# A change to a kernel

A Trainium2 kernel in raw Bass. Each change is traced through the code before it is run; then its result is given, and at the end why.

## The inputs

From the reference program:

~~~python
D_MODEL = 1024
BATCH = 1
SEQ = 1024
DEPTH = 1
GRID_W = 64
D_CONV = 512
CONV_WIDTH = 31
N_HEADS = 8
HEAD_DIM = 64
D_ATTN = N_HEADS * HEAD_DIM
WIN_H_MAX = 8
WIN_W = 16
N_EXPERTS = 64
TOP_K = 8
N_GROUPS = 8
TOPK_GROUPS = 4
D_EXPERT = 256
D_SHARED = 256
ROUTE_SCALE = 2.5
DISPATCH_BLOCK = 128
EPS = 1e-6
SPLITS = (D_CONV, 2 * D_CONV, 2 * D_CONV + D_ATTN, 2 * D_CONV + 2 * D_ATTN,
          2 * D_CONV + 3 * D_ATTN, 2 * D_CONV + 3 * D_ATTN + D_MODEL)
D_IN = 2 * D_CONV + 3 * D_ATTN + 2 * D_MODEL
kernel_name = 'hybrid_conformer_natten_moe_block'
_drawn_inputs = setup_inputs
def setup_inputs(seed: int = 0) -> dict:
    key = jax.random.key(seed)
    ks = jax.random.split(key, 24)
    L = DEPTH
    f32 = jnp.float32
    def nrm(k, shape, scale):
        return jax.random.normal(k, shape, f32) * scale
    return {
        'x': nrm(ks[0], (BATCH, SEQ, D_MODEL), 1.0),
        'norm_mix_g': 1.0 + nrm(ks[1], (L, D_MODEL), 0.02),
        'w_in': nrm(ks[2], (L, D_MODEL, D_IN), D_MODEL ** -0.5),
        'q_norm_g': 1.0 + nrm(ks[3], (L, HEAD_DIM), 0.02),
        'k_norm_g': 1.0 + nrm(ks[4], (L, HEAD_DIM), 0.02),
        'rpb': nrm(ks[5], (L, N_HEADS, 2 * WIN_H_MAX - 1, 2 * WIN_W - 1), 0.5),
        'conv_dw_w': nrm(ks[6], (L, CONV_WIDTH, 1, D_CONV), CONV_WIDTH ** -0.5),
        'conv_dw_b': nrm(ks[7], (L, D_CONV), 0.02),
        'conv_ln_g': 1.0 + nrm(ks[8], (L, D_CONV), 0.02),
        'conv_ln_b': nrm(ks[9], (L, D_CONV), 0.02),
        'w_conv_out': nrm(ks[10], (L, D_CONV, D_MODEL), D_CONV ** -0.5),
        'w_attn_out': nrm(ks[11], (L, D_ATTN, D_MODEL), D_ATTN ** -0.5),
        'w_o': nrm(ks[12], (L, D_MODEL, D_MODEL), D_MODEL ** -0.5),
        'norm_ffn_g': 1.0 + nrm(ks[13], (L, D_MODEL), 0.02),
        'w_router': nrm(ks[14], (L, D_MODEL, N_EXPERTS), D_MODEL ** -0.5),
        'router_bias': nrm(ks[15], (L, N_EXPERTS), 0.01),
        'w_exp_gate': nrm(ks[16], (L, N_EXPERTS, D_MODEL, D_EXPERT), D_MODEL ** -0.5),
        'w_exp_up': nrm(ks[17], (L, N_EXPERTS, D_MODEL, D_EXPERT), D_MODEL ** -0.5),
        'w_exp_down': nrm(ks[18], (L, N_EXPERTS, D_EXPERT, D_MODEL), D_EXPERT ** -0.5),
        'w_sh_gate': nrm(ks[19], (L, D_MODEL, D_SHARED), D_MODEL ** -0.5),
        'w_sh_up': nrm(ks[20], (L, D_MODEL, D_SHARED), D_MODEL ** -0.5),
        'w_sh_down': nrm(ks[21], (L, D_SHARED, D_MODEL), D_SHARED ** -0.5),
    }
def setup_inputs(seed=0):
    import zlib
    import numpy as np
    out = dict(_drawn_inputs(seed))
    spreads = {}
    factors = {'q_norm_g': 2.783, 'k_norm_g': 2.877}
    for name, (base, spread) in spreads.items():
        noise = np.random.default_rng([zlib.crc32(name.encode()), seed]).standard_normal(out[name].shape)
        drawn = base * np.exp(spread * noise) if base else spread * noise
        out[name] = __import__('jax').numpy.asarray(drawn.astype(out[name].dtype))
    for name, factor in factors.items():
        out[name] = (out[name] * factor).astype(out[name].dtype)
    return out
~~~

## The kernel

This version passes the check below. Parts that the changes do not touch are left out, as marked.

~~~python
from contextlib import ExitStack, nullcontext
import numpy as np
import concourse.bass as bass
from concourse import mybir
P = 128
T = 1024
D = 1024
NT = T // P
KD = D // P
D_CONV = 512
NC = D_CONV // P
TAPS = 31
PAD = TAPS // 2
CPAD = T + 2 * PAD
HEADS = 8
HD = 64
D_ATTN = HEADS * HD
PAIRS = HEADS // 2
GRID_W = 64
ROWS = T // GRID_W
WIN_H = 8
WIN_W = 16
WKEYS = WIN_H * GRID_W
RELH = 2 * WIN_H - 1
RELW = 2 * WIN_W - 1
RPB_PAD = 64
EXP = 64
GROUPS = 8
PER_GROUP = EXP // GROUPS
TOP_K = 8
F = 256
KF = F // P
WEXP = (2 * KD * F) + KF * D
MAXBLK = T * TOP_K // P + EXP
NBUF = 4
ROUTE_SCALE = 2.5
EPS = 1e-6
BIG = 65536.0
NEG = -1e30
ALU = mybir.AluOpType
ACT = mybir.ActivationFunctionType
F32 = mybir.dt.float32
I32 = mybir.dt.int32
BF16 = mybir.dt.bfloat16
SLOTC = 6
AX = mybir.AxisListType.X
C_ID, C_TRI, C_ONE, C_IOTA, C_MASK, C_ROW, C_EPS, C_PID, C_EMPTY, C_BASE = 0, 128, 256, 384, 512, 576, 584, 585, 586, 587
C_END = C_BASE + MAXBLK + 4
S_DW, S_DB, S_LG, S_LB, S_QG, S_KG, S_END = 0, NC * TAPS, NC * TAPS + 4, NC * TAPS + 8, NC * TAPS + 12, NC * TAPS + 13, NC * TAPS + 14
def build(nc, x, w_in, w_conv_out, w_attn_out, w_o, w_router, w_gate, w_up, w_down,
          w_sh_gate, w_sh_up, w_sh_down, mix_g, ffn_g, router_bias, rpb_rev, small, consts, out):
    with ExitStack() as ctx:
        def sb(name, cols, dt=F32):
            return ctx.enter_context(nc.sbuf_tensor(name, [P, cols], dt))
        def sem(name):
            return ctx.enter_context(nc.semaphore(name))
        h2_rows = nc.dram_tensor("h2_rows", [T, D], F32).ap()
        arena = sb("arena", 24704)
        qT = arena[:, 0:4096].rearrange("p (a t) -> p a t", a=PAIRS)
        kT = arena[:, 4096:8192].rearrange("p (a t) -> p a t", a=PAIRS)
        x_first = arena[:, 0:8192].rearrange("p (t d) -> p t d", t=NT)
# ... lines 62 to 66 left out
        conv_u = arena[:, 20608:24704].rearrange("p (c t) -> p c t", c=NC)
        rpb_raw = arena[:, 20608:20608 + PAIRS * RELH * GRID_W]
        h2T = arena[:, 16384:24576].rearrange("p (k t) -> p k t", k=KD)
        hx = sb("hx", 8192)
        hT = hx[:, :].rearrange("p (k t) -> p k t", k=KD)
        x2 = hx[:, :].rearrange("p (t d) -> p t d", t=NT)
        bias_t = sb("bias_t", PAIRS * RELH * GRID_W)
        biasT = bias_t[:, :].rearrange("p (a r c) -> p a r c", a=PAIRS, r=RELH)
        slot_key = bias_t[:, 0:512]
# ... lines 76 to 78 left out
        end_i = bias_t[:, 1352:1416].bitcast(I32)
# ... lines 80 to 84 left out
        hsT2 = [bias_t[:, 2048 + F * i:2048 + F * (i + 1)] for i in range(2)]
        silu2 = [bias_t[:, 2560 + F * i:2560 + F * (i + 1)] for i in range(2)]
        rt = bias_t[:, 3072:3328]
        wring = sb("wring", 8192)
        wchunk = [wring[:, 4096 * i:4096 * (i + 1)] for i in range(2)]
        onehot = [bias_t[:, o:o + NT * P // 2].bitcast(BF16).rearrange("p (t j) -> p t j", t=NT) for o in (512, 3328)]
        y_sb = [wring[:, 2048 + 1024 * i:2048 + 1024 * (i + 1)] for i in range(2)]
        wr_sb = wring[:, 4096 + 2048:4096 + 2048 + 512].rearrange("p (k e) -> p k e", k=KD)
        wshd_sb = wring[:, 4096:4096 + 2048].rearrange("p (k n) -> p k n", k=KF)
        wshgu_sb = wring[:, 0:4096].rearrange("p (g k f) -> p g k f", g=2, k=KD)
        xr_t = sb("xr_t", 2048)
        hr_t = sb("hr_t", 2048)
        xr = [xr_t[:, D * i:D * (i + 1)] for i in range(2)]
        hr = [hr_t[:, D * i:D * (i + 1)] for i in range(2)]
# ... lines 99 to 113 left out
        ps = [ctx.enter_context(nc.psum_tensor(f"ps{i}", [P, 512], F32)) for i in range(8)]
        s = {n: sem(n) for n in """const_in small_in row_in rpb_in x_in0 x_in1 x0_in x1_in x2_in x3_in x4_in x5_in x6_in x7_in w_in0 w_in1 wo_in vo_in misc_in
# ... lines 116 to 121 left out
            xo_done x2_ready h2_out h2_T h2T_evA h2T_evD r_done scores_ready
            sh_done shs_ready shh_ready shT_done shT_ev shd_done acc_ready
            rt_step sel_ready sum_ready cum_done blk_done tab_ready
            oh_step oh_ready idx_done idx_step xg_in0 xg_in1 xT_done xT_evA xT_evD gu_done silu_ready hs_ready
            hsT_done hsT_ev y_done y_evA y_evD y_out to_ready wl0 wl1 w_ready acc_out row_parts weight_ready weight_parts""".split()}
        def gchunk(slot, part, m):
            c = wchunk[slot]
            c = c[:, 0:2 * KD * P].rearrange("p (k n) -> p k n", k=KD) if part == "gate" else c[:, 2 * KD * P:2 * (KD + NC) * P].rearrange("p (k n) -> p k n", k=NC)
            return c[:, :, P * (m % 2):P * (m % 2) + P]
# ... lines 131 to 138 left out
        NPLAIN = len(plain)
        wload = [0, 0]
        chunk_at = []
        for i in range(NPLAIN + KD):
# ... lines 143 to 145 left out
            chunk_at.append((slot, wload[slot]))
        def chunk_used(eng, i):
            if i < NPLAIN:
                name, n = (("ag_done", NC), ("ag_done", 2 * NC), ("qk_done", NT), ("qk_done", 2 * NT), ("v_done", NT))[i]
            else:
                name, n = "m_done", 4 * (i - NPLAIN + 1)
            eng.wait_ge(s[name], n)
        def chunk_here(eng, i):
            eng.wait_ge(s[f"w_in{chunk_at[i][0]}"], chunk_at[i][1])
        def arena_w(e4, part):
            base = e4 * WEXP
            if part == "gu":
                return arena[:, bass.ds(base, 2 * KD * F)].rearrange("p (g k f) -> p g k f", g=2, k=KD)
            return arena[:, bass.ds(base + 2 * KD * F, KF * D)].rearrange("p (k n) -> p k n", k=KF)
        AG_STEPS = [(0, 0), (1, 0), (0, 1), (1, 1), (2, 0), (2, 1), (3, 0), (3, 1)]
        LN_STEP = 10
        scores = [rt[:, EXP * i:EXP * (i + 1)] for i in range(2)]
# ... lines 163 to 184 left out
        def load_plain(sp, i):
            slot = chunk_at[i][0]
            c = wchunk[slot].rearrange("p (k n) -> p k n", k=KD)
            at = 0
            for c0, n in plain[i]:
                sp.dma_start(c[:, :, at:at + n], w_in_k[:, :, c0:c0 + n]).then_inc(s[f"w_in{slot}"], 16)
                at += n
        def load_gates(sp, g):
            i = NPLAIN + g
            chunk_used(sp, i - 2)
            slot = chunk_at[i][0]
            c = wchunk[slot]
            c0 = 2 * P * (g % 4)
            gate0, w_k = ((GB0, ao_k), (GA0, co_k))[g // 4]
            sp.dma_start(c[:, 0:2 * KD * P].rearrange("p (k n) -> p k n", k=KD), w_in_k[:, :, gate0 + c0:gate0 + c0 + 2 * P]).then_inc(s[f"w_in{slot}"], 16)
            sp.dma_start(c[:, 2 * KD * P:2 * (KD + NC) * P].rearrange("p (k n) -> p k n", k=NC), w_k[:, :, c0:c0 + 2 * P]).then_inc(s[f"w_in{slot}"], 16)
        def load_expert(sp, e, buf, par):
            gu = arena_w(buf, "gu")
            for g, w in ((0, w_gate), (1, w_up)):
                sp.dma_start(gu[:, g].rearrange("p k f -> p (k f)"), w[bass.ds(e, 1)].rearrange("e (p k) f -> p (e k f)", k=KD)
                             ).then_inc(s[f"wl{par}"], 16)
            sp.dma_start(arena_w(buf, "dn").rearrange("p k n -> p (k n)"), w_down[bass.ds(e, 1)].rearrange("e (p k) n -> p (e k n)", k=KF)
                         ).then_inc(s[f"wl{par}"], 16)
        def expert_here(sp, e, par):
            if isinstance(e, int):
                v = 48 * (e // 2 + 1)
            else:
                v = 24 * e + (48 if par == 0 else 24)
            sp.wait_ge(s[f"wl{par}"], v)
            sp.sem_inc(s["w_ready"], 1)
        def query_block(pool, r, a):
            for hh in range(2):
                pr = slice(64 * hh, 64 * hh + 64)
                pool.tensor_copy(qblk[a % 2][pr, 64 * hh:64 * hh + 64], qT[pr, a, bass.ds(r * GRID_W, GRID_W)]
                                 ).then_inc(s["qblk_ready"], 1)
        def gather(pool, b, u, last_token):
            if isinstance(b, int):
                pool.wait_ge(s["idx_step"], 3 * b + 3)
                if b >= 2:
                    pool.wait_ge(s["xT_done"], b - 1)
            else:
                steps, turned = pool.to_reg(3 * b + 3), pool.to_reg(b - 1)
                pool.wait_ge(s["h2_out"], 16 * NT)
                pool.wait_ge(s["idx_step"], steps)
                pool.wait_ge(s["xT_done"], turned)
            pool.indirect_dma_start(hr[u % 2], None, h2_rows, bass.IndirectOffsetOnAxis(ap=idx_i[:, u:u + 1], axis=0),
                                    bounds_check=last_token, oob_is_err=False).then_inc(s[f"xg_in{u % 2}"], 16)
        def expert_of(eng, b):
            return eng.value_load(blk_i[0:1, bass.ds(b, 1)], min_val=0, max_val=EXP - 1)
        def window(r):
            if isinstance(r, int):
                return min(max(r - WIN_H // 2, 0), ROWS - WIN_H)
            first = (r > WIN_H // 2) * (r - WIN_H // 2) - (r > ROWS - WIN_H // 2) * (r - (ROWS - WIN_H // 2))
            return first.with_bounds(min_val=0, max_val=ROWS - WIN_H)
        def value_tile(r0):
            return (r0 % 2) * NT + r0 // 2
        def key_start(pe, r):
            return window(r) * GRID_W if isinstance(r, int) else pe.snap(window(r) * GRID_W)
        def value_start(pe, r):
            if isinstance(r, int):
                return value_tile(window(r)) * D_ATTN
            return pe.snap(value_tile(pe.snap(window(r))) * D_ATTN)
        def all_rows(eng, row):
            row(0, first=True)
            with eng.Fori(0, (ROWS - 2) // 2) as q:
                row(q * 2 + 1)
                row(q * 2 + 2)
            row(ROWS - 1, last=True)
        def score(pe, it, a, k0):
            pe.wait_ge(s["qblk_ready"], 2 * it + 2)
            mm = pe.matmul(ps[a][:, :], qblk[a % 2][:, :], kT[:, a, bass.ds(k0, WKEYS)], start=True, stop=True)
            mm.then_inc(s["s_done"], 1)
        def turn_p(pe, it, a):
            pe.wait_ge(s["p_ready"], it + 3)
            pe.wait_ge(s["pT_ev"], it + 1)
            for j in range(4):
                mm = pe.transpose(ps[4 + a % 2][:, P * j:P * j + P], half[4 + a % 2][:, P * j:P * j + P], ident)
            mm.then_inc(s["pT_done"], 1)
        def values(pe, it, a, v0):
            pe.wait_ge(s["pT_ev"], it + 3)
            pe.wait_ge(s["o_ev"], it + 4)
            for j in range(4):
                mm = pe.matmul(ps[6][:, 0:P], half[6 + a % 2][:, P * j:P * j + P],
                               arena[:, bass.ds(v0 + (8192 + j * D_ATTN + a * P), P)], start=(j == 0), stop=(j == 3))
            mm.then_inc(s["o_done"], 1)
        def turn_o(pe, it, a):
            pe.wait_ge(s["o_ev"], it + 5)
            pe.wait_ge(s["oT_ev"], 2 * it + 2)
            pe.transpose(ps[7][:, 0:P], osb[a % 2][:, :], ident).then_inc(s["oT_done"], 1)
        def slots(pe, b, par, e):
            pe.wait_ge(s["oh_ready"], b + 1)
            if not (isinstance(b, int) and b == 0):
                pe.wait_ge(s["idx_step"], 3 * b)
            for t in range(NT):
                mm = pe.matmul(ps[6][:, 256:256 + SLOTC], onehot[par][:, t, :], slot_tab[:, bass.ds(SLOTC * e + SLOTC * EXP * t, SLOTC)],
                               start=(t == 0), stop=(t == NT - 1))
            mm.then_inc(s["idx_done"], 1)
        def turn_x(pe, b, par):
            pe.wait_ge(s[f"xg_in{par}"], 8 * b + (16 if par == 0 else 8))
            if not (isinstance(b, int) and b == 0):
                pe.wait_ge(s["xT_evA"], b)
                pe.wait_ge(s["xT_evD"], b)
            for k in range(KD):
                mm = pe.transpose(ps[k // 4][:, P * (k % 4):P * (k % 4) + P], hr[par][:, k * P:(k + 1) * P], ident)
            mm.then_inc(s["xT_done"], 1)
        def gate_up(pe, b, par, e):
            pe.wait_ge(s["w_ready"], e + 1)
            pe.wait_ge(s["xT_evA"], b + 1)
            pe.wait_ge(s["xT_evD"], b + 1)
            if not (isinstance(b, int) and b == 0):
                pe.wait_ge(s["hs_ready"], b)
            for k in range(KD):
                mm = pe.matmul(ps[2 + par][:, :], xr[par][:, k * P:(k + 1) * P], gu_cols(e, k), start=(k == 0), stop=(k == KD - 1))
            mm.then_inc(s["gu_done"], 1)
        def turn_h(pe, b, par):
            pe.wait_ge(s["hs_ready"], b + 2)
            pe.wait_ge(s["hsT_ev"], b + 1)
            for k in range(KF):
                mm = pe.transpose(ps[7][:, P * k:P * k + P], hs2[par][:, P * k:P * k + P], ident)
            mm.then_inc(s["hsT_done"], 1)
        def down(pe, b, par, e):
            pe.wait_ge(s["hsT_ev"], b + 2)
            pe.wait_ge(s["y_evA"], b + 1)
            pe.wait_ge(s["y_evD"], b + 1)
            for n in range(2):
                for k in range(KF):
                    mm = pe.matmul(ps[4 + n][:, :], hsT2[par][:, P * k:P * k + P], dn_cols(e, k, n), start=(k == 0), stop=(k == KF - 1))
            mm.then_inc(s["y_done"], 1)
        def gu_cols(e, k):
            buf = (e % NBUF) * WEXP
            return arena[:, bass.ds(buf + k * F, KD * F + F)].rearrange("p (a f) -> p a f", f=F)[:, ::KD, :]
        def dn_cols(e, k, n):
            return arena[:, bass.ds((e % NBUF) * WEXP + (2 * KD * F + k * D + 512 * n), 512)]
        def rms_act(act, count, t, src):
            act.activation(hr[t % 2], src, ACT.Square, accum_out=st[:, t:t + 1]).then_inc(s["ssq_ready"], 1)
            act.wait_ge(s["ssq_ready"], count + 1)
            act.activation(st[:, 8 + t:9 + t], st[:, t:t + 1], ACT.Sqrt, bias=eps, scale=1.0 / D).then_inc(s["rms_ready"], 1)
        def hT_act(act, t):
            act.wait_ge(s["h_T"], t + 1)
            act.activation(hT[:, 0:4, P * t:P * t + P], ps[2 * (t % 2)][:, :].rearrange("p (k t) -> p k t", k=4), ACT.Copy).then_inc(s["hT_evA"], 1)
        def copy_pT(act, it, a):
            act.wait_ge(s["pT_done"], it + 3)
            act.wait_ge(s["o_done"], it + 1)
            act.activation(half[6 + a % 2], ps[4 + a % 2][:, :], ACT.Copy).then_inc(s["pT_ev"], 1)
        def copy_xT_act(act, b, par):
            act.wait_ge(s["xT_done"], b + 1)
            if not (isinstance(b, int) and b == 0):
                act.wait_ge(s["gu_done"], b)
            act.activation(xr[par][:, 0:512], ps[0][:, :], ACT.Copy).then_inc(s["xT_evA"], 1)
        def copy_hT(act, b, par):
            act.wait_ge(s["hsT_done"], b + 2)
            act.activation(hsT2[par], ps[7][:, 0:F], ACT.Copy).then_inc(s["hsT_ev"], 1)
        def store_acc(act, j):
            act.wait_ge(s["acc_ready"], 2 * (j + 1))
            act.dma_start(out_t[j], x2[:, j, :]).then_inc(s["acc_out"], 16)
        def all_blocks(eng, nblk, body):
            for u in range(4):
                body(u, u)
            with eng.Fori(1, MAXBLK // 4) as q:
                with eng.If(nblk > q * 4):
                    for u in range(4):
                        body(q * 4 + u, u)
        def silu_act(act, b, par):
            act.wait_ge(s["gu_done"], b + 2)
            if not (isinstance(b, int) and b == 0):
                act.wait_ge(s["hs_ready"], b)
            act.activation(silu2[par], ps[2 + par][:, 0:F], ACT.Silu).then_inc(s["silu_ready"], 1)
# ... lines 352 to 369 left out
        def tap_start(i):
            return min(3 * min(i, 2 * NT) + 5 * min(max(i - 2 * NT, 0), NT) + 4 * max(i - 3 * NT, 0), NC * TAPS)
        def bias_max(dve, it, a, d0):
            dve.wait_ge(s["s_done"], it + 1)
            dve.tensor_tensor(half[a].rearrange("p (r c) -> p r c", r=WIN_H), ps[a][:, :].rearrange("p (r c) -> p r c", r=WIN_H),
                              biasT[:, a, bass.ds(d0, WIN_H), :], ALU.add).then_inc(s["s_biased"], 1)
            dve.wait_ge(s["s_biased"], it + 1)
            dve.tensor_reduce(st[:, 80 + a:81 + a], half[a], AX, ALU.max, negate=True).then_inc(s["negmax_ready"], 1)
        def out_rows(dve, it, a):
            dve.wait_ge(s["p_ready"], it + 3)
            dve.reciprocal(st[:, 96 + a:97 + a], st[:, 88 + a:89 + a]).then_inc(s["rowinv_ready"], 1)
            dve.wait_ge(s["rowinv_ready"], it + 1)
            dve.wait_ge(s["o_done"], it + 3)
            dve.wait_ge(s["oT_done"], it + 1)
            dve.tensor_scalar(osb[a % 2][:, :], ps[6][:, 0:P], st[:, 96 + a:97 + a], None, ALU.mult).then_inc(s["o_ev"], 1)
        def out_cols(dve, it, a, r):
            dve.wait_ge(s["oT_done"], it + 3)
            for hh in range(2):
                pr = slice(64 * hh, 64 * hh + 64)
                dve.tensor_copy(attnT[pr, a, bass.ds(r * GRID_W, GRID_W)], ps[7][pr, 64 * hh:64 * hh + 64]
                                ).then_inc(s["oT_ev"], 1)
# ... lines 391 to 421 left out
            dve.tensor_scalar(weight[t % 2], r_mo, r_inv, ROUTE_SCALE, ALU.mult, ALU.mult).then_inc(s["weight_ready"], 1)
        def one_hot(dve, b, par):
            e = 0 if isinstance(b, int) and b == 0 else expert_of(dve, b)
            keys = slot_key.rearrange("p (t e) -> p e t", t=NT)[:, bass.ds(e, 1), :].rearrange("p e t -> p (e t)")
            dve.tensor_scalar(gcol[par], keys, cst[:, bass.ds(C_BASE + b, 1)], None, ALU.subtract).then_inc(s["oh_step"], 1)
            dve.wait_ge(s["oh_step"], b + 1)
            if not (isinstance(b, int) and b < 2):
                dve.wait_ge(s["idx_done"], b - 1)
            dve.tensor_tensor(onehot[par], gcol[par].unsqueeze(2).to_broadcast([P, NT, P]), iota.unsqueeze(1).to_broadcast([P, NT, P]), ALU.is_equal
                              ).then_inc(s["oh_ready"], 1)
        def slot_rows(dve, b, u):
            dve.wait_ge(s["idx_done"], b + 1)
            if not (isinstance(b, int) and b < 4):
                dve.wait_ge(s["to_ready"], b - 3)
            dve.tensor_reduce(slot_w2[:, :, u], ps[6][:, 256:256 + SLOTC].rearrange("p (a c) -> p a c", a=2), AX, ALU.add).then_inc(s["idx_step"], 1)
            dve.wait_ge(s["idx_step"], 3 * b + 1)
            dve.tensor_scalar(idx_i[:, u:u + 1], slot_w2[:, 0, u:u + 1], BIG, None, ALU.add).then_inc(s["idx_step"], 1)
            dve.tensor_scalar(idx_i[:, 8 + u:9 + u], slot_w2[:, 0, u:u + 1], BIG, cst[:, C_EMPTY:C_EMPTY + 1], ALU.add, ALU.min
                              ).then_inc(s["idx_step"], 1)
        def copy_xT_dve(dve, b, par):
            dve.wait_ge(s["xT_done"], b + 1)
            if not (isinstance(b, int) and b == 0):
                dve.wait_ge(s["gu_done"], b)
            dve.tensor_copy(xr[par][:, 512:1024], ps[1][:, :]).then_inc(s["xT_evD"], 1)
        def weigh(dve, b, u):
            par = u % 2
            dve.wait_ge(s["silu_ready"], b + 1)
            dve.wait_ge(s["idx_step"], 3 * b + 3)
            if not (isinstance(b, int) and b == 0):
                dve.wait_ge(s["hsT_done"], b)
            dve.scalar_tensor_tensor(out=hs2[par].rearrange("p (k q) -> p q k", k=KF), in0=silu2[par].rearrange("p (q k) -> p q k", k=KF),
                                     scalar=slot_w2[:, 1, u:u + 1], in1=ps[2 + par][:, F:2 * F].rearrange("p (q k) -> p q k", k=KF),
                                     op0=ALU.mult, op1=ALU.mult).then_inc(s["hs_ready"], 1)
        block = ctx.enter_context(nc.Block())
        @block.sync
        def _(sp):
            sp.dma_start(x_first[:, 0, :], x_t[0]).then_inc(s["x0_in"], 16)
            sp.dma_start(cst[:, :], consts).then_inc(s["const_in"], 16)
            sp.dma_start(gate_row[:, :], mix_g.partition_broadcast(P)).then_inc(s["row_in"], 16)
            for t in range(1, NT):
                sp.dma_start(x_first[:, t, :], x_t[t]).then_inc(s[f"x{t}_in"], 16)
                if t == 3:
                    load_plain(sp, 0)
            sp.dma_start(sml[:, :], small).then_inc(s["small_in"], 16)
            load_plain(sp, 1)
            for i in range(2, NPLAIN):
                chunk_used(sp, i - 2)
                load_plain(sp, i)
            load_gates(sp, 0)
            sp.wait_ge(s["v_ev"], NT)
            sp.dma_start(v_rows[0:64, NT:2 * NT - 1, :], v_rows[64:128, 0:NT - 1, :]).then_inc(s["vo_in"], 16)
            sp.dma_start(v_rows[64:128, NT:2 * NT - 1, :], v_rows[0:64, 1:NT, :]).then_inc(s["vo_in"], 16)
            load_gates(sp, 1)
            for g in range(2, 6):
                load_gates(sp, g)
            sp.wait_ge(s["m_done"], 2 * KD)
            sp.dma_start(wo_sb, w_o.rearrange("(k p) n -> p k n", p=P)).then_inc(s["wo_in"], 16)
            sp.dma_start(gate_row[:, :], ffn_g.partition_broadcast(P)).then_inc(s["row_in"], 16)
            for g in range(6, 8):
                load_gates(sp, g)
            sp.wait_ge(s["merged_ready"], 2 * KD)
            for t in range(NT):
                if t >= 2:
                    sp.wait_ge(s["x2_ready"], 2 * (t - 1))
                sp.dma_start(xr[t % 2], x_t[t]).then_inc(s[f"x_in{t % 2}"], 16)
                if t == 0:
                    chunk_used(sp, NPLAIN + 7)
                    sp.dma_start(rb_row, router_bias.partition_broadcast(P)).then_inc(s["misc_in"], 16)
                    sp.dma_start(wr_sb, w_router.rearrange("(p k) e -> p k e", k=KD)).then_inc(s["misc_in"], 16)
                    sp.dma_start(wshgu_sb[:, 0], w_sh_gate.rearrange("(p k) f -> p k f", k=KD)).then_inc(s["misc_in"], 16)
                    sp.dma_start(wshgu_sb[:, 1], w_sh_up.rearrange("(p k) f -> p k f", k=KD)).then_inc(s["misc_in"], 16)
                    sp.dma_start(wshd_sb, w_sh_down.rearrange("(p k) n -> p k n", k=KF)).then_inc(s["misc_in"], 16)
            sp.wait_ge(s["xo_done"], 2 * NT)
            for e in range(NBUF):
                if e == 2:
                    sp.wait_ge(s["sh_done"], NT)
                load_expert(sp, e, e, e % 2)
                if e:
                    expert_here(sp, e - 1, (e - 1) % 2)
            sp.wait_ge(s["tab_ready"], 3)
            with sp.Fori(0, EXP // NBUF - 1) as q:
                for j in range(NBUF):
                    last = sp.value_load(end_i[0:1, bass.ds(q * NBUF + j, 1)], min_val=0, max_val=MAXBLK)
                    sp.wait_ge(s["y_done"], last)
                    load_expert(sp, q * NBUF + (NBUF + j), j, j % 2)
                    expert_here(sp, q * NBUF + (NBUF + j - 1), (j - 1) % 2)
            expert_here(sp, EXP - 1, 1)
        @block.gpsimd
        def _(pool):
            for c in range(NC):
# ... lines 512 to 548 left out
                pool.tensor_copy(tab[:, :, :, i], row_less_big.unsqueeze(2).to_broadcast([P, NT, EXP])).then_inc(s["row_parts"], 1)
# ... lines 550 to 552 left out
                    pool.tensor_tensor(row_less_big, row_less_big, tab[:, :, 0, i], ALU.subtract).then_inc(s["row_parts"], 1)
# ... lines 554 to 561 left out
                    pool.tensor_copy(tab[:, t, :, 3 + i], w).then_inc(s["weight_parts"], 1)
# ... lines 563 to 565 left out
                        pool.tensor_tensor(w, w, tab[:, t, :, 3 + i], ALU.subtract).then_inc(s["weight_parts"], 1)
# ... lines 567 to 575 left out
            def body(b, u):
                gather(pool, b + 3, (u + 3) % 4, last_token)
                copied, before, named = pool.to_reg(b + 2), pool.to_reg(16 * b), pool.to_reg(b + 1)
                pool.wait_ge(s["acc_out"], 16 * (NT + 1))
                if not (isinstance(b, int) and b == 0):
                    pool.wait_ge(s["y_out"], before)
                pool.tensor_copy(to_i[:, 0:1], idx_i[:, 8 + u:9 + u]).then_inc(s["to_ready"], 1)
                pool.wait_ge(s["acc_out"], 16 * (NT + 1))
                pool.wait_ge(s["to_ready"], named)
                pool.wait_ge(s["y_evA"], copied)
                pool.wait_ge(s["y_evD"], copied)
                pool.indirect_dma_start(out, bass.IndirectOffsetOnAxis(ap=to_i[:, 0:1], axis=0),
                                        y_sb[u % 2], None, bounds_check=last_row, oob_is_err=True, compute_op=ALU.add
                                        ).then_inc(s["y_out"], 16)
# ... lines 590 to 592 left out
        def _(pe):
# ... lines 594 to 621 left out
            def value_rows(t):
                if t >= 2:
                    pe.wait_ge(s["v_ev"], t - 1)
                for k in range(KD):
                    mm = pe.matmul(ps[4 + t % 2][:, :], hT[:, k, P * t:P * t + P], wchunk[0][:, 512 * k:512 * k + 512],
                                   start=(k == 0), stop=(k == KD - 1))
                mm.then_inc(s["v_done"], 1)
# ... lines 629 to 791 left out
            pe.sem_inc(s["gu_done"], 1)
            pe.sem_inc(s["hsT_done"], 1)
            nblk = pe.value_load(end_i[0:1, EXP - 1:EXP], min_val=0, max_val=MAXBLK)
            turn_x(pe, 0, 0)
            pe.wait_ge(s["acc_ready"], 2 * NT)
            gate_up(pe, 0, 0, 0)
            turn_x(pe, 1, 1)
            turn_h(pe, 0, 0)
            gate_up(pe, 1, 1, expert_of(pe, 1))
            def body(b, u):
                slots(pe, b + 3, (u + 1) % 2, expert_of(pe, b + 3))
                turn_x(pe, b + 2, u % 2)
                down(pe, b, u % 2, expert_of(pe, b))
                turn_h(pe, b + 1, (u + 1) % 2)
                gate_up(pe, b + 2, u % 2, expert_of(pe, b + 2))
            all_blocks(pe, nblk, body)
        @block.scalar
        def _(act):
            act.wait_ge(s["const_in"], 16)
            def rms(t):
                act.wait_ge(s[f"x{t}_in"], 16)
                if t >= 2:
                    act.wait_ge(s["h_T"], t - 1)
                rms_act(act, t, t, x_first[:, t, :])
            def sigmoid(it):
                act.wait_ge(s["ag_done"], it + 1)
                if it >= 2:
                    act.wait_ge(s["u_ready"], it - 1)
                act.activation(half[it % 2], ps[5 + 2 * (it % 2)][:, :], ACT.Sigmoid).then_inc(s["sig_ready"], 1)
# ... lines 821 to 871 left out
            def squares(n):
                if n:
                    act.wait_ge(s["var_done"], 1)
                for c in range(NC):
                    act.wait_ge(s["cen_ready"], n * NC + c + 1)
                    act.activation(half[2 + c], conv_u[:, c, 512 * n:512 * n + 512], ACT.Square).then_inc(s["csq_ready"], 1)
            def deviation(n):
                act.wait_ge(s["var_done"], n + 1)
                if n:
                    act.wait_ge(s["lrstd_ready"], 1)
                act.activation(half[6], ps[6 + n][:, :], ACT.Sqrt, bias=eps, scale=1.0 / D_CONV).then_inc(s["sd_ready"], 1)
            def conv_silu(n):
                for c in range(NC):
                    act.wait_ge(s["un_ready"], n * NC + c + 1)
                    act.activation(conv_u[:, c, 512 * n:512 * n + 512], conv_u[:, c, 512 * n:512 * n + 512], ACT.Silu,
                                   scale=sml[:, S_LG + c:S_LG + c + 1], bias=sml[:, S_LB + c:S_LB + c + 1]).then_inc(s["uT_ready"], 1)
# ... lines 888 to 921 left out
            for i in range(NT + 1):
# ... lines 923 to 927 left out
                if i >= 1:
                    j = i - 1
                    act.wait_ge(s["shT_done"], j + 1)
                    if j >= 2:
                        act.wait_ge(s["shd_done"], 2 * (j - 1))
                    act.activation(hsT2[j % 2], ps[7][:, 0:F], ACT.Copy).then_inc(s["shT_ev"], 1)
                if i >= 2:
                    store_acc(act, i - 2)
            store_acc(act, NT - 1)
            act.dma_start(out_t[NT], x2[:, 0, :]).then_inc(s["acc_out"], 16)
            act.wait_ge(s["tab_ready"], 3)
            nblk = act.value_load(end_i[0:1, EXP - 1:EXP], min_val=0, max_val=MAXBLK)
            act.sem_inc(s["hsT_ev"], 1)
            act.sem_inc(s["y_evA"], 1)
            copy_xT_act(act, 0, 0)
            silu_act(act, 0, 0)
            copy_xT_act(act, 1, 1)
            copy_hT(act, 0, 0)
            def body(b, u):
                silu_act(act, b + 1, (u + 1) % 2)
                copy_xT_act(act, b + 2, u % 2)
                act.wait_ge(s["y_done"], b + 1)
                if not (isinstance(b, int) and b < 2):
                    act.wait_ge(s["y_out"], 16 * b - 16)
                act.activation(y_sb[u % 2][:, 0:512], ps[4][:, :], ACT.Copy).then_inc(s["y_evA"], 1)
                copy_hT(act, b + 1, (u + 1) % 2)
            all_blocks(act, nblk, body)
        @block.vector
        def _(dve):
            def norm(t):
                norm_rows(dve, t, t, x_first[:, t, :], t >= 2 and ("h_T", t - 1), hr[t % 2])
            def copy_hT_dve(j):
                dve.wait_ge(s["h_T"], j + 1)
                dve.tensor_copy(hT[:, 4:8, P * j:P * j + P], ps[2 * (j % 2) + 1][:, :].rearrange("p (k t) -> p k t", k=4)).then_inc(s["hT_evD"], 1)
            def glu(it):
                c, n = AG_STEPS[it]
                dve.wait_ge(s["sig_ready"], it + 1)
                dve.tensor_tensor(conv_in[:, c, PAD + 512 * n:PAD + 512 * n + 512], ps[4 + 2 * (it % 2)][:, :],
                                  half[it % 2], ALU.mult).then_inc(s["u_ready"], 1)
# ... lines 967 to 1020 left out
            def center(n):
                dve.wait_ge(s["mu_done"], n + 1)
                for c in range(NC):
                    u = conv_u[:, c, 512 * n:512 * n + 512]
                    dve.scalar_tensor_tensor(out=u, in0=ps[4 + n][:, :], scalar=-1.0 / D_CONV, in1=u, op0=ALU.mult, op1=ALU.add).then_inc(s["cen_ready"], 1)
# ... lines 1026 to 1056 left out
            def step(ins):
                count[0] += 1
                ins.then_inc(s["rt_step"], 1)
                dve.wait_ge(s["rt_step"], count[0])
# ... lines 1061 to 1097 left out
            def block_table():
                dve.wait_ge(s["blk_done"], 1)
                dve.tensor_copy(blk_i[0:1, 0:MAXBLK], ps[5][0:1, P:P + MAXBLK]).then_inc(s["tab_ready"], 1)
                dve.wait_ge(s["tab_ready"], 3)
# ... lines 1102 to 1127 left out
            nblk = dve.value_load(end_i[0:1, EXP - 1:EXP], min_val=0, max_val=MAXBLK)
            dve.sem_inc(s["hs_ready"], 1)
            dve.sem_inc(s["y_evD"], 1)
            copy_xT_dve(dve, 0, 0)
            weigh(dve, 0, 0)
            copy_xT_dve(dve, 1, 1)
            def body(b, u):
                weigh(dve, b + 1, (u + 1) % 4)
                slot_rows(dve, b + 3, (u + 3) % 4)
                copy_xT_dve(dve, b + 2, u % 2)
                one_hot(dve, b + 4, u % 2)
                dve.wait_ge(s["y_done"], b + 1)
                if not (isinstance(b, int) and b < 2):
                    dve.wait_ge(s["y_out"], 16 * b - 16)
                dve.tensor_copy(y_sb[u % 2][:, 512:1024], ps[5][:, :]).then_inc(s["y_evD"], 1)
            all_blocks(dve, nblk, body)
def _constants():
    p = np.arange(P)
    c = np.zeros((P, C_END), np.float32)
    c[:, C_ID:C_ID + P] = np.eye(P)
    c[:, C_TRI:C_TRI + P] = p[:, None] < p[None, :]
    c[:, C_ONE:C_ONE + P] = 1.0
    c[:, C_IOTA:C_IOTA + P] = p[None, :]
    q = p % GRID_W
    start = np.clip(q - WIN_W // 2, 0, GRID_W - WIN_W)
    col = np.arange(GRID_W)[None, :]
    c[:, C_MASK:C_MASK + GRID_W] = (col >= start[:, None]) & (col < start[:, None] + WIN_W)
    t = np.arange(NT)[None, :]
    c[:, C_ROW:C_ROW + NT] = P * t + p[:, None] - BIG
    c[:, C_EMPTY] = T + p
    c[:, C_EPS] = EPS
    c[:, C_PID] = p
    c[:, C_BASE:C_BASE + MAXBLK + 4] = P * np.arange(MAXBLK + 4)[None, :]
    return c
def kernel(x, norm_mix_g, w_in, q_norm_g, k_norm_g, rpb, conv_dw_w, conv_dw_b, conv_ln_g, conv_ln_b, w_conv_out,
# ... lines 1163 to 1165 left out
    def chan(v):
        return np.asarray(v).reshape(NC, P, -1).transpose(1, 0, 2).reshape(P, -1)
    small = np.concatenate([chan(np.asarray(conv_dw_w)[0, :, 0, :].T), chan(conv_dw_b[0]), chan(conv_ln_g[0]), chan(conv_ln_b[0]),
                            np.tile(np.asarray(q_norm_g)[0], 2)[:, None], np.tile(np.asarray(k_norm_g)[0], 2)[:, None]], axis=1)
# ... lines 1170 to 1180 left out
    args = [nc.dram_tensor(k, v.shape, mybir.dt.from_np(v.dtype), kind="ExternalInput").ap() for k, v in arrays.items()]
    out = nc.dram_tensor("out", (T + P, D), F32, kind="ExternalOutput").ap()
# ... lines 1183 to 1186 left out
~~~

## The check

Each version is built for the chip and then run in the instruction-level simulator with its race detector on. The run must end, and the outputs must be finite and agree with the reference within bounds. A version can fail by a data race, a semaphore race, a deadlock, NaN or inf, wrong values, a read of memory that it has not written, or a refusal by the build. The simulator fills memory that was never written with NaN and refuses most reads of bytes that still belong to an earlier tile.

## Change 1, to the kernel above

~~~diff
--- before.py
+++ after.py
@@ -25,14 +25,18 @@
 RELW = 2 * WIN_W - 1
 RPB_PAD = 64
 EXP = 64
+ARENA = 24704
 GROUPS = 8
 PER_GROUP = EXP // GROUPS
 TOP_K = 8
 F = 256
 KF = F // P
-WEXP = (2 * KD * F) + KF * D
+GU = 2 * KD * F
+DN = KF * D
+HALF_GU = GU // 2
 MAXBLK = T * TOP_K // P + EXP
-NBUF = 4
+NGU = 2
+NDN = 4
 ROUTE_SCALE = 2.5
 EPS = 1e-6
 BIG = 65536.0
@@ -42,6 +46,7 @@
 F32 = mybir.dt.float32
 I32 = mybir.dt.int32
 BF16 = mybir.dt.bfloat16
+F32R = mybir.dt.float32r
 SLOTC = 6
 AX = mybir.AxisListType.X
 C_ID, C_TRI, C_ONE, C_IOTA, C_MASK, C_ROW, C_EPS, C_PID, C_EMPTY, C_BASE = 0, 128, 256, 384, 512, 576, 584, 585, 586, 587
@@ -55,7 +60,9 @@
         def sem(name):
             return ctx.enter_context(nc.semaphore(name))
         h2_rows = nc.dram_tensor("h2_rows", [T, D], F32).ap()
-        arena = sb("arena", 24704)
+        main_at = -(-nc.sbuf_base // 32) * 32
+        main = sb("main", ARENA + 8192 + 2048)
+        arena = main[:, 0:ARENA]
         qT = arena[:, 0:4096].rearrange("p (a t) -> p a t", a=PAIRS)
         kT = arena[:, 4096:8192].rearrange("p (a t) -> p a t", a=PAIRS)
         x_first = arena[:, 0:8192].rearrange("p (t d) -> p t d", t=NT)
@@ -67,9 +74,15 @@
         conv_u = arena[:, 20608:24704].rearrange("p (c t) -> p c t", c=NC)
         rpb_raw = arena[:, 20608:20608 + PAIRS * RELH * GRID_W]
         h2T = arena[:, 16384:24576].rearrange("p (k t) -> p k t", k=KD)
-        hx = sb("hx", 8192)
-        hT = hx[:, :].rearrange("p (k t) -> p k t", k=KD)
-        x2 = hx[:, :].rearrange("p (t d) -> p t d", t=NT)
+        hx = main[:, ARENA:ARENA + 8192]
+        hT = hx.rearrange("p (k t) -> p k t", k=KD)
+        x2 = hx.rearrange("p (t d) -> p t d", t=NT)
+        xr_t = main[:, ARENA + 8192:ARENA + 8192 + 2048]
+        raw_gu = main[:, 0:NGU * GU]
+        raw_dn = main[:, NGU * GU:NGU * GU + NDN * DN]
+        PARTS = NGU * GU + NDN * DN
+        w_lo = nc.alloc_sbuf_tensor_at("w_lo", [P, 2 * GU], F32R, offset=main_at + 4 * PARTS)
+        w_hi = nc.alloc_sbuf_tensor_at("w_hi", [P, 2 * GU], F32R, offset=main_at + 4 * (PARTS + 2 * GU))
         bias_t = sb("bias_t", PAIRS * RELH * GRID_W)
         biasT = bias_t[:, :].rearrange("p (a r c) -> p a r c", a=PAIRS, r=RELH)
         slot_key = bias_t[:, 0:512]
@@ -85,14 +98,16 @@
         hsT2 = [bias_t[:, 2048 + F * i:2048 + F * (i + 1)] for i in range(2)]
         silu2 = [bias_t[:, 2560 + F * i:2560 + F * (i + 1)] for i in range(2)]
         rt = bias_t[:, 3072:3328]
+        wring_at = -(-nc.sbuf_base // 32) * 32
         wring = sb("wring", 8192)
+        x_hi = nc.alloc_sbuf_tensor_at("x_hi", [P, 2 * D], F32R, offset=wring_at + 4 * 4096)
+        x_lo = nc.alloc_sbuf_tensor_at("x_lo", [P, 2 * D], F32R, offset=wring_at + 4 * 6144)
         wchunk = [wring[:, 4096 * i:4096 * (i + 1)] for i in range(2)]
         onehot = [bias_t[:, o:o + NT * P // 2].bitcast(BF16).rearrange("p (t j) -> p t j", t=NT) for o in (512, 3328)]
         y_sb = [wring[:, 2048 + 1024 * i:2048 + 1024 * (i + 1)] for i in range(2)]
         wr_sb = wring[:, 4096 + 2048:4096 + 2048 + 512].rearrange("p (k e) -> p k e", k=KD)
         wshd_sb = wring[:, 4096:4096 + 2048].rearrange("p (k n) -> p k n", k=KF)
         wshgu_sb = wring[:, 0:4096].rearrange("p (g k f) -> p g k f", g=2, k=KD)
-        xr_t = sb("xr_t", 2048)
         hr_t = sb("hr_t", 2048)
         xr = [xr_t[:, D * i:D * (i + 1)] for i in range(2)]
         hr = [hr_t[:, D * i:D * (i + 1)] for i in range(2)]
@@ -122,8 +137,8 @@
             xo_done x2_ready h2_out h2_T h2T_evA h2T_evD r_done scores_ready
             sh_done shs_ready shh_ready shT_done shT_ev shd_done acc_ready
             rt_step sel_ready sum_ready cum_done blk_done tab_ready
-            oh_step oh_ready idx_done idx_step xg_in0 xg_in1 xT_done xT_evA xT_evD gu_done silu_ready hs_ready
-            hsT_done hsT_ev y_done y_evA y_evD y_out to_ready wl0 wl1 w_ready acc_out row_parts weight_ready weight_parts""".split()}
+            oh_step oh_ready idx_done idx_step xg_in0 xg_in1 xT_done xT_hi xT_lo gu_done silu_ready hs_ready
+            hsT_done hsT_ev y_done y_evA y_evD y_out to_ready gl0 gl1 dl0 dl1 gu_here dn_here w_hi_ready w_lo_ready acc_out row_parts weight_ready weight_parts""".split()}
         def gchunk(slot, part, m):
             c = wchunk[slot]
             c = c[:, 0:2 * KD * P].rearrange("p (k n) -> p k n", k=KD) if part == "gate" else c[:, 2 * KD * P:2 * (KD + NC) * P].rearrange("p (k n) -> p k n", k=NC)
@@ -152,11 +167,6 @@
             eng.wait_ge(s[name], n)
         def chunk_here(eng, i):
             eng.wait_ge(s[f"w_in{chunk_at[i][0]}"], chunk_at[i][1])
-        def arena_w(e4, part):
-            base = e4 * WEXP
-            if part == "gu":
-                return arena[:, bass.ds(base, 2 * KD * F)].rearrange("p (g k f) -> p g k f", g=2, k=KD)
-            return arena[:, bass.ds(base + 2 * KD * F, KF * D)].rearrange("p (k n) -> p k n", k=KF)
         AG_STEPS = [(0, 0), (1, 0), (0, 1), (1, 1), (2, 0), (2, 1), (3, 0), (3, 1)]
         LN_STEP = 10
         scores = [rt[:, EXP * i:EXP * (i + 1)] for i in range(2)]
@@ -198,20 +208,21 @@
             gate0, w_k = ((GB0, ao_k), (GA0, co_k))[g // 4]
             sp.dma_start(c[:, 0:2 * KD * P].rearrange("p (k n) -> p k n", k=KD), w_in_k[:, :, gate0 + c0:gate0 + c0 + 2 * P]).then_inc(s[f"w_in{slot}"], 16)
             sp.dma_start(c[:, 2 * KD * P:2 * (KD + NC) * P].rearrange("p (k n) -> p k n", k=NC), w_k[:, :, c0:c0 + 2 * P]).then_inc(s[f"w_in{slot}"], 16)
-        def load_expert(sp, e, buf, par):
-            gu = arena_w(buf, "gu")
+        def load_gu(sp, e, par):
+            gu = raw_gu[:, GU * par:GU * (par + 1)].rearrange("p (g k f) -> p g k f", g=2, k=KD)
             for g, w in ((0, w_gate), (1, w_up)):
                 sp.dma_start(gu[:, g].rearrange("p k f -> p (k f)"), w[bass.ds(e, 1)].rearrange("e (p k) f -> p (e k f)", k=KD)
-                             ).then_inc(s[f"wl{par}"], 16)
-            sp.dma_start(arena_w(buf, "dn").rearrange("p k n -> p (k n)"), w_down[bass.ds(e, 1)].rearrange("e (p k) n -> p (e k n)", k=KF)
-                         ).then_inc(s[f"wl{par}"], 16)
-        def expert_here(sp, e, par):
+                             ).then_inc(s[f"gl{par}"], 16)
+        def load_dn(sp, e, j):
+            sp.dma_start(raw_dn[:, DN * j:DN * (j + 1)], w_down[bass.ds(e, 1)].rearrange("e (p k) n -> p (e k n)", k=KF)
+                         ).then_inc(s[f"dl{j % 2}"], 16)
+        def here(sp, name, per, e, par):
             if isinstance(e, int):
-                v = 48 * (e // 2 + 1)
+                v = 16 * per * (e // 2 + 1)
             else:
-                v = 24 * e + (48 if par == 0 else 24)
-            sp.wait_ge(s[f"wl{par}"], v)
-            sp.sem_inc(s["w_ready"], 1)
+                v = 8 * per * e + (16 * per if par == 0 else 8 * per)
+            sp.wait_ge(s[("gl" if name == "gu_here" else "dl") + str(par)], v)
+            sp.sem_inc(s[name], 1)
         def query_block(pool, r, a):
             for hh in range(2):
                 pr = slice(64 * hh, 64 * hh + 64)
@@ -282,19 +293,21 @@
         def turn_x(pe, b, par):
             pe.wait_ge(s[f"xg_in{par}"], 8 * b + (16 if par == 0 else 8))
             if not (isinstance(b, int) and b == 0):
-                pe.wait_ge(s["xT_evA"], b)
-                pe.wait_ge(s["xT_evD"], b)
+                pe.wait_ge(s["xT_lo"], 2 * b)
             for k in range(KD):
                 mm = pe.transpose(ps[k // 4][:, P * (k % 4):P * (k % 4) + P], hr[par][:, k * P:(k + 1) * P], ident)
             mm.then_inc(s["xT_done"], 1)
         def gate_up(pe, b, par, e):
-            pe.wait_ge(s["w_ready"], e + 1)
-            pe.wait_ge(s["xT_evA"], b + 1)
-            pe.wait_ge(s["xT_evD"], b + 1)
+            pe.wait_ge(s["w_hi_ready"], 2 * e + 2)
+            pe.wait_ge(s["w_lo_ready"], 2 * e + 2)
+            pe.wait_ge(s["xT_hi"], 2 * b + 2)
+            pe.wait_ge(s["xT_lo"], 2 * b + 2)
             if not (isinstance(b, int) and b == 0):
                 pe.wait_ge(s["hs_ready"], b)
             for k in range(KD):
-                mm = pe.matmul(ps[2 + par][:, :], xr[par][:, k * P:(k + 1) * P], gu_cols(e, k), start=(k == 0), stop=(k == KD - 1))
+                cols = slice(D * par + P * k, D * par + P * k + P)
+                for i, (xp, wp) in enumerate(((x_hi, w_hi), (x_hi, w_lo), (x_lo, w_hi))):
+                    mm = pe.matmul(ps[2 + par][:, :], xp[:, cols], gu_cols(wp, e, k), start=(k == 0 and i == 0), stop=(k == KD - 1 and i == 2))
             mm.then_inc(s["gu_done"], 1)
         def turn_h(pe, b, par):
             pe.wait_ge(s["hs_ready"], b + 2)
@@ -303,6 +316,7 @@
                 mm = pe.transpose(ps[7][:, P * k:P * k + P], hs2[par][:, P * k:P * k + P], ident)
             mm.then_inc(s["hsT_done"], 1)
         def down(pe, b, par, e):
+            pe.wait_ge(s["dn_here"], e + 1)
             pe.wait_ge(s["hsT_ev"], b + 2)
             pe.wait_ge(s["y_evA"], b + 1)
             pe.wait_ge(s["y_evD"], b + 1)
@@ -310,11 +324,28 @@
                 for k in range(KF):
                     mm = pe.matmul(ps[4 + n][:, :], hsT2[par][:, P * k:P * k + P], dn_cols(e, k, n), start=(k == 0), stop=(k == KF - 1))
             mm.then_inc(s["y_done"], 1)
-        def gu_cols(e, k):
-            buf = (e % NBUF) * WEXP
-            return arena[:, bass.ds(buf + k * F, KD * F + F)].rearrange("p (a f) -> p a f", f=F)[:, ::KD, :]
+        def gu_cols(w, e, k):
+            return w[:, bass.ds((e % 2) * GU + k * F, KD * F + F)].rearrange("p (a f) -> p a f", f=F)[:, ::KD, :]
         def dn_cols(e, k, n):
-            return arena[:, bass.ds((e % NBUF) * WEXP + (2 * KD * F + k * D + 512 * n), 512)]
+            return raw_dn[:, bass.ds((e % NDN) * DN + (k * D + 512 * n), 512)]
+        def first_block(eng, b, e, e_before, split):
+            if isinstance(b, int) and b == 0:
+                split(eng, b, e)
+            else:
+                with eng.If(e > e_before):
+                    split(eng, b, e)
+        def split_hi(act, b, e):
+            act.wait_ge(s["gu_here"], e + 1)
+            if not (isinstance(b, int) and b == 0):
+                act.wait_ge(s["gu_done"], b)
+            for j in range(2):
+                act.activation(w_hi[:, bass.ds((e % 2) * GU + j * HALF_GU, HALF_GU)], raw_gu[:, bass.ds((e % NGU) * GU + j * HALF_GU, HALF_GU)],
+                               ACT.Copy).then_inc(s["w_hi_ready"], 1)
+        def split_lo(dve, b, e):
+            for j in range(2):
+                dve.wait_ge(s["w_hi_ready"], 2 * e + (1 + j))
+                dve.tensor_tensor(w_lo[:, bass.ds((e % 2) * GU + j * HALF_GU, HALF_GU)], raw_gu[:, bass.ds((e % NGU) * GU + j * HALF_GU, HALF_GU)],
+                                  w_hi[:, bass.ds((e % 2) * GU + j * HALF_GU, HALF_GU)], ALU.subtract).then_inc(s["w_lo_ready"], 1)
         def rms_act(act, count, t, src):
             act.activation(hr[t % 2], src, ACT.Square, accum_out=st[:, t:t + 1]).then_inc(s["ssq_ready"], 1)
             act.wait_ge(s["ssq_ready"], count + 1)
@@ -330,7 +361,8 @@
             act.wait_ge(s["xT_done"], b + 1)
             if not (isinstance(b, int) and b == 0):
                 act.wait_ge(s["gu_done"], b)
-            act.activation(xr[par][:, 0:512], ps[0][:, :], ACT.Copy).then_inc(s["xT_evA"], 1)
+            for j in range(2):
+                act.activation(x_hi[:, D * par + 512 * j:D * par + 512 * j + 512], ps[j][:, :], ACT.Copy).then_inc(s["xT_hi"], 1)
         def copy_hT(act, b, par):
             act.wait_ge(s["hsT_done"], b + 2)
             act.activation(hsT2[par], ps[7][:, 0:F], ACT.Copy).then_inc(s["hsT_ev"], 1)
@@ -439,10 +471,10 @@
             dve.tensor_scalar(idx_i[:, 8 + u:9 + u], slot_w2[:, 0, u:u + 1], BIG, cst[:, C_EMPTY:C_EMPTY + 1], ALU.add, ALU.min
                               ).then_inc(s["idx_step"], 1)
         def copy_xT_dve(dve, b, par):
-            dve.wait_ge(s["xT_done"], b + 1)
-            if not (isinstance(b, int) and b == 0):
-                dve.wait_ge(s["gu_done"], b)
-            dve.tensor_copy(xr[par][:, 512:1024], ps[1][:, :]).then_inc(s["xT_evD"], 1)
+            for j in range(2):
+                dve.wait_ge(s["xT_hi"], 2 * b + (1 + j))
+                dve.tensor_tensor(x_lo[:, D * par + 512 * j:D * par + 512 * j + 512], ps[j][:, :],
+                                  x_hi[:, D * par + 512 * j:D * par + 512 * j + 512], ALU.subtract).then_inc(s["xT_lo"], 1)
         def weigh(dve, b, u):
             par = u % 2
             dve.wait_ge(s["silu_ready"], b + 1)
@@ -492,20 +524,30 @@
                     sp.dma_start(wshgu_sb[:, 1], w_sh_up.rearrange("(p k) f -> p k f", k=KD)).then_inc(s["misc_in"], 16)
                     sp.dma_start(wshd_sb, w_sh_down.rearrange("(p k) n -> p k n", k=KF)).then_inc(s["misc_in"], 16)
             sp.wait_ge(s["xo_done"], 2 * NT)
-            for e in range(NBUF):
-                if e == 2:
-                    sp.wait_ge(s["sh_done"], NT)
-                load_expert(sp, e, e, e % 2)
-                if e:
-                    expert_here(sp, e - 1, (e - 1) % 2)
+            for e in range(NGU):
+                load_gu(sp, e, e)
+            for e in range(NDN):
+                load_dn(sp, e, e)
+            for e in range(NGU):
+                here(sp, "gu_here", 2, e, e)
+            for e in range(NDN - 1):
+                here(sp, "dn_here", 1, e, e % 2)
             sp.wait_ge(s["tab_ready"], 3)
-            with sp.Fori(0, EXP // NBUF - 1) as q:
-                for j in range(NBUF):
-                    last = sp.value_load(end_i[0:1, bass.ds(q * NBUF + j, 1)], min_val=0, max_val=MAXBLK)
+            for e in range(2, 4):
+                sp.wait_ge(s["w_lo_ready"], 2 * e - 2)
+                load_gu(sp, e, e % 2)
+                here(sp, "gu_here", 2, e, e % 2)
+            with sp.Fori(0, EXP // NDN - 1) as q:
+                for j in range(NDN):
+                    e = q * NDN + (NDN + j)
+                    sp.wait_ge(s["w_lo_ready"], 2 * e - 2)
+                    load_gu(sp, e, j % 2)
+                    last = sp.value_load(end_i[0:1, bass.ds(q * NDN + j, 1)], min_val=0, max_val=MAXBLK)
                     sp.wait_ge(s["y_done"], last)
-                    load_expert(sp, q * NBUF + (NBUF + j), j, j % 2)
-                    expert_here(sp, q * NBUF + (NBUF + j - 1), (j - 1) % 2)
-            expert_here(sp, EXP - 1, 1)
+                    load_dn(sp, e, j)
+                    here(sp, "gu_here", 2, e, j % 2)
+                    here(sp, "dn_here", 1, q * NDN + (NDN + j - 1), (j - 1) % 2)
+            here(sp, "dn_here", 1, EXP - 1, 1)
         @block.gpsimd
         def _(pool):
             for c in range(NC):
@@ -794,8 +836,8 @@
             nblk = pe.value_load(end_i[0:1, EXP - 1:EXP], min_val=0, max_val=MAXBLK)
             turn_x(pe, 0, 0)
             pe.wait_ge(s["acc_ready"], 2 * NT)
+            turn_x(pe, 1, 1)
             gate_up(pe, 0, 0, 0)
-            turn_x(pe, 1, 1)
             turn_h(pe, 0, 0)
             gate_up(pe, 1, 1, expert_of(pe, 1))
             def body(b, u):
@@ -939,13 +981,19 @@
             nblk = act.value_load(end_i[0:1, EXP - 1:EXP], min_val=0, max_val=MAXBLK)
             act.sem_inc(s["hsT_ev"], 1)
             act.sem_inc(s["y_evA"], 1)
+            act.wait_ge(s["acc_out"], 16 * (NT + 1))
+            first_block(act, 0, 0, None, split_hi)
             copy_xT_act(act, 0, 0)
+            e1 = expert_of(act, 1)
+            first_block(act, 1, e1, 0, split_hi)
+            copy_xT_act(act, 1, 1)
             silu_act(act, 0, 0)
-            copy_xT_act(act, 1, 1)
             copy_hT(act, 0, 0)
+            first_block(act, 2, expert_of(act, 2), e1, split_hi)
             def body(b, u):
                 silu_act(act, b + 1, (u + 1) % 2)
                 copy_xT_act(act, b + 2, u % 2)
+                first_block(act, b + 3, expert_of(act, b + 3), expert_of(act, b + 2), split_hi)
                 act.wait_ge(s["y_done"], b + 1)
                 if not (isinstance(b, int) and b < 2):
                     act.wait_ge(s["y_out"], 16 * b - 16)
@@ -1128,9 +1176,13 @@
             nblk = dve.value_load(end_i[0:1, EXP - 1:EXP], min_val=0, max_val=MAXBLK)
             dve.sem_inc(s["hs_ready"], 1)
             dve.sem_inc(s["y_evD"], 1)
+            first_block(dve, 0, 0, None, split_lo)
             copy_xT_dve(dve, 0, 0)
+            e1 = expert_of(dve, 1)
+            first_block(dve, 1, e1, 0, split_lo)
+            copy_xT_dve(dve, 1, 1)
             weigh(dve, 0, 0)
-            copy_xT_dve(dve, 1, 1)
+            first_block(dve, 2, expert_of(dve, 2), e1, split_lo)
             def body(b, u):
                 weigh(dve, b + 1, (u + 1) % 4)
                 slot_rows(dve, b + 3, (u + 3) % 4)
@@ -1140,6 +1192,7 @@
                 if not (isinstance(b, int) and b < 2):
                     dve.wait_ge(s["y_out"], 16 * b - 16)
                 dve.tensor_copy(y_sb[u % 2][:, 512:1024], ps[5][:, :]).then_inc(s["y_evD"], 1)
+                first_block(dve, b + 3, expert_of(dve, b + 3), expert_of(dve, b + 2), split_lo)
             all_blocks(dve, nblk, body)
 def _constants():
     p = np.arange(P)
~~~

### Trace

1. Hunks in diff order.
 - Constants: GU=4096, DN=2048, HALF_GU=2048, NGU=2, NDN=4, F32R.
 - `main` has 34944 columns: arena 0..24704, hx 24704..32896, xr_t 32896..34944.
 - New views: raw_gu 0..8192, raw_dn 8192..16384, w_lo 16384..24576, w_hi 24576..32768.
 - x_hi is laid at wring 4096..6144, x_lo at 6144..8192.
 - Semaphores xT_evA, xT_evD, wl0, wl1, w_ready give way to xT_hi, xT_lo, gl0/1, dl0/1, gu_here, dn_here, w_hi_ready, w_lo_ready.
 - `load_expert`/`expert_here` become `load_gu`, `load_dn`, `here`.
 - `turn_x`, `gate_up` (three products), `down`, `gu_cols`, `dn_cols` are altered; `first_block`, `split_hi`, `split_lo` are added.
 - `copy_xT_act` writes x_hi; `copy_xT_dve` writes x_lo.
 - The sync queue's preload and loop change; PE, scalar and vector prologues and bodies are reordered or extended.

2. Space and bounds. PARTS = 8192 + 8192 = 16384, so w_hi ends at 32768, before xr_t. The largest `gu_cols` slice is e%2=1, k=7: 4096+1792+2304 = 8192, the exact width. `dn_cols` peaks at 3*2048+1024+512+512 = 8192, also exact. Allocations are regrouped with alignment slack only.

3. Do the aliases overwrite live data? w_hi covers x2, which the output DMAs read. Before its first split the scalar engine executes `act.wait_ge(s["acc_out"], 16 * (NT + 1))`, the sum of all nine stores. w_lo covers h2T; vector writes it only after `w_hi_ready`, which follows that wait, and the stores follow the shared experts through `acc_ready`. x_hi/x_lo cover wshd_sb and wr_sb; scalar writes x_hi after the same wait, and vector follows xT_hi. That wait and those chains cover the printed users.

4. raw_dn columns 12288..16384 are now loaded after `xo_done` but without the removed `sp.wait_ge(s["sh_done"], NT)`. Formerly expert 2 spanned 12288..18432 and met h2T at 16384. The new loads stop at 16384, where h2T begins. The arena names in the omitted lines cannot be checked; no printed user of 12288..16384 is live then.

5. Operands. The matmul pairs F32R with F32R into fp32 PSUM, one 512-column bank. Accumulation starts only at k=0,i=0 and stops at k=7,i=2. Vector's x_lo subtraction has one PSUM input, as the Trainium skill's PSUM page requires (at most one). The Trainium skill does not say whether writes under F32R need anything more. hi*hi + hi*lo + lo*hi omits only the lo*lo product.

6. x buffers. For b=2, scalar waits `gu_done` ≥ 2. The seed is 1 and block 0 makes 2, so the reader of parity 0 has finished. Vector waits xT_hi 2b+1, then 2b+2, so it reads ps[j] after scalar has. PE's next `turn_x` waits xT_lo ≥ 2b, which covers both reads. Banks and buffers are guarded.

7. Weight splits. For a first block b of expert e, slot e%2 last served e-2, whose last block is at most b-2. `act.wait_ge(s["gu_done"], b)` means blocks through b-2 are done. For block 2 with e=2 it needs 2, which is block 0. `split_lo` waits 2e+1 and 2e+2. Reload of raw_gu waits w_lo_ready ≥ 2e-2 = 2(e-2)+2, exactly the split of e-2. These counts assume that every expert has at least one block. An expert without tokens would leave w_hi_ready two short and hang PE if the omitted table gave it no block, but the average load is 1024*8/64 = 128 tokens with a router bias scale of 0.01, so an empty expert is unlikely. Past the last block the omitted table sets the expert number; no verdict rests there.

8. Prologue progress. PE now runs turn_x(0), turn_x(1), gate_up(0). Scalar's copy_xT(1) needs xT_done 2, given before gate_up(0). PE's turn_x(1) needs xT_lo 2, from vector's copy 0. Scalar's silu(0) needs gu_done 2. Vector's weigh(0) gives hs_ready 2, turn_h(0) gives hsT_done 2, and copy_hT(0) passes. Block 2's split then meets gu_done 2. Body 0: PE turn_x(2), scalar copy 2, split 3 at gu_done 3, then y_done 1. Nothing circles.

9. Can the sync queue starve the others? At e=4 it waits w_lo_ready 6, the split of expert 2. That needs down weights of experts 0 and 1 at most, and dn_here already stands at 3. Waiting for the last y of expert e-4 needs at most the split of e-2, while gu_here has reached e-1. In a middle trip, e=20, gu_here covers 19 and dn_here covers 18. The last, e=63, waits 124, and `here(sp, "dn_here", 1, EXP - 1, 1)` closes it. No deadlock.

10. Targets of `here`. gu: e=2 gives 32*2=64; e=4 gives 64+32=96; e=5 gives 80+16=96, all equal to complete sums. dn: e=3 in the loop gives 24+8=32; e=4 gives 32+16=48. The numbers are correct, but can other increments meet them? For gl0, expert 2 is issued only after `here` 0 and w_lo_ready, so one expert is outstanding per semaphore. In the loop each gu load is awaited in its own trip.

11. For dl, the preload is `for e in range(NDN): load_dn(sp, e, e)`, with `.then_inc(s[f"dl{j % 2}"], 16)`. Experts 0 and 2 both go to dl0, and 1 and 3 both to dl1, with no wait between any of them. Then `here(sp, "dn_here", 1, 0, 0)` waits dl0 ≥ 16, while 32 are in flight. Likewise expert 1 waits dl1 ≥ 16 with expert 3 outstanding.

12. Does sharing one queue order them? The Trainium skill's DMA page says no: up to 16 engines finish independently, and with two DMAs on one semaphore a later transfer's early engine increments can fill the count before the earlier transfer lands. For instance 12 engines of expert 0 plus 4 of expert 2 reach 16. The gu waits between issue and the dn wait involve gl0 and gl1 only. So dl0 ≥ 16 can be met by different increments.

13. Did the old preload have this? It issued expert 0, expert 1, then `expert_here(sp, e - 1, ...)` for 0 before expert 2, and for 1 before expert 3. Each parity had one expert outstanding at its wait. The new split of issue loop and wait loop removes those interleaved waits. In the new steady loop, load_dn(4) on dl0 comes after expert 2's wait at 32, so only the preload has the ambiguity.

14. Weighing. Alias lifetimes, split slots, PSUM reads and progress close on printed lines. What remains is the unconditional preload: two unordered DMAs share dl0 and the wait takes half their sum. It is independent of input and comes before any down projection. The consequent memory race on raw_dn is secondary to the ambiguous wait itself. The forecast is a semaphore race at the first dl0 wait; the main doubt is whether the detector treats transfers of one queue as ordered.

Verdict before the run: it fails with a semaphore race (chance of passing: 22 in 100).

### Result

The version failed with a semaphore race.

~~~text
SemaphoreRace: SP (I-142) waits for semaphore $212 dl0 >= 16, which can be met by SP (I-133) (incremented it to 16) and also by SP (I-135) (incremented it to 32): on hardware the wait may pass after either.
~~~

## Trying a fix

Steps 11 to 13 already name this fault: SP I-142 waits dl0 >= 16 while I-133 and I-135, experts 0 and 2, are both in flight. The dl1 wait has the same slip with experts 1 and 3. A repair must wait for expert e-2 before issuing e.

~~~diff
--- before.py
+++ after.py
@@ -528,9 +528,10 @@
                 load_gu(sp, e, e)
             for e in range(NDN):
+                if e >= 2:
+                    here(sp, "dn_here", 1, e - 2, e % 2)
                 load_dn(sp, e, e)
             for e in range(NGU):
                 here(sp, "gu_here", 2, e, e)
-            for e in range(NDN - 1):
-                here(sp, "dn_here", 1, e, e % 2)
+            here(sp, "dn_here", 1, NDN - 2, 0)
             sp.wait_ge(s["tab_ready"], 3)
             for e in range(2, 4):
~~~

Experts 2 and 3 are now issued only after the waits for 0 and 1 at 16, so each wait's target is its semaphore's whole outstanding sum. `dn_here` still reaches 3 before the loop, and the new waits depend only on loads already issued, so no cycle arises. A second fault could still show behind this one: an overlap with an arena tensor named in left-out lines, or the float32r values. Passing is the likelier outcome. Chance of passing: 77 in 100.

The patched version passed the check.

The run confirms that the patched preload passes the simulator's check; the version was not run on a chip. The patch cures the fault, but "A repair must wait for expert e-2 before issuing e" is too strong: a semaphore per slot would also do. Given up are the overlaps of down load 0 with 2 and 3 and of 1 with 3, and the preload's `gu_here` signals now come after two down waits.

## Why change 1 failed

As step 12 says, transfers from one issuing engine need not complete in order, and two in flight on one semaphore can fill a count together. An increment that a wait does not count is safe if it is ordered after the wait or after the counted increments; here it was neither. The program could go wrong on a chip too: `dn_here` could release `down` while part of expert 0's weights had not landed.

The trace in hindsight. The forecast was right. Steps 11, 12 and 13 decided the case and hold. The result settles the doubt in step 14: the detector does not take the completion increments of the two transfers as ordered by their shared queue. Step 3 is slightly off: `w_hi` ends at column 32768 and leaves the last 128 columns of `x2` alone; the waits that the step names are unaffected. Steps 4 and 7 rested partly on left-out lines, the other arena users and the table past the last block; the patched version's pass shows no fault there for the inputs run. The hang that step 7 named for an expert without tokens is not touched by the patch, so the patched version still has that dependence if the table in the left-out lines gives such an expert no block.

To carry over. When a preload is changed from alternating loads and waits to all loads first, count for each semaphore how many DMAs are in flight at each wait; a wait for less than their sum is safe only where each increment that it does not count is ordered after the wait or after the increments that it counts. A separate semaphore per slot, a wait for the whole sum, or the earlier load awaited before the next one on that semaphore is issued each settles it.
